# Semaphore waits around the per-head squares on the Activation engine and the evacuation of the recurrent half of the output projection into A

A Trainium2 kernel in raw Bass, reviewed for correctness before it was run.

## The reference

~~~python
import jax, jax.numpy as jnp
from jax import lax
import numpy as np
D_MODEL = 2048
BATCH = 1
SEQ = 512
DEPTH = 1
DEC_BATCH = 8
DEC_SEQ = 1
PAST_LEN = 2048
PAGE_SIZE = 128
D_ATT = D_MODEL // 2
D_LRU = D_MODEL - D_ATT
HEAD_DIM = 128
N_ATT_HEADS = D_ATT // HEAD_DIM
N_LRU_BLOCKS = 8
LRU_BLOCK = D_LRU // N_LRU_BLOCKS
CONV_W = 4
LRU_C = 8.0
D_FF = 4 * D_MODEL
Q_BLOCK = 128
D_IN_COLS = 3 * D_ATT + N_ATT_HEADS + 2 * D_LRU
EPS = 1e-6
NEG_INF = -1e30
kernel_name = 'hymba_rglru_fox_decode_step'
def rms_norm(x, g):
    xf = x.astype(jnp.float32)
    y = xf * lax.rsqrt(jnp.mean(xf * xf, axis=-1, keepdims=True) + EPS)
    return (y * g.astype(jnp.float32)).astype(x.dtype)
def causal_conv(x, buf, w, b):
    T = x.shape[1]
    xp = jnp.concatenate([buf.astype(x.dtype), x], axis=1)
    out = b
    for j in range(CONV_W):
        out = out + w[j] * xp[:, j:j + T]
    return out.astype(x.dtype), xp[:, T:]
def rg_lru(x, h0, wa, ba, wx, bx, lam):
    B, T, _ = x.shape
    xb = x.reshape(B, T, N_LRU_BLOCKS, LRU_BLOCK)
    r = jax.nn.sigmoid((jnp.einsum('btnc,ncd->btnd', xb, wa).reshape(B, T, D_LRU) + ba).astype(jnp.float32))
    i = jax.nn.sigmoid((jnp.einsum('btnc,ncd->btnd', xb, wx).reshape(B, T, D_LRU) + bx).astype(jnp.float32))
    log_a = -LRU_C * r * jax.nn.softplus(-lam.astype(jnp.float32))
    a = jnp.exp(log_a)
    b_in = jnp.sqrt(-jnp.expm1(2.0 * log_a)) * i * x.astype(jnp.float32)
    def step(h, ab):
        a_t, b_t = ab
        h = a_t * h + b_t
        return h, h
    h_T, hs = lax.scan(step, h0.astype(jnp.float32), (a.swapaxes(0, 1), b_in.swapaxes(0, 1)))
    return hs.swapaxes(0, 1).astype(x.dtype), h_T.astype(x.dtype)
def fox_block(q_blk, q_pos, Fq, k_all, v_all, Fk, k_pos):
    s = jnp.einsum('bqhd,bkhd->bhqk', q_blk.astype(jnp.float32), k_all.astype(jnp.float32)) * (HEAD_DIM ** -0.5)
    s = s + (Fq.transpose(0, 2, 1)[:, :, :, None] - Fk.transpose(0, 2, 1)[:, :, None, :])
    mask = k_pos[None, :] <= q_pos[:, None]
    s = jnp.where(mask[None, None], s, NEG_INF)
    p = jax.nn.softmax(s, axis=-1)
    return jnp.einsum('bhqk,bkhd->bqhd', p, v_all.astype(jnp.float32))
def forgetting_attention(q, k_all, v_all, logf_all, n_past):
    B, Tq = q.shape[0], q.shape[1]
    Tk = k_all.shape[1]
    F = jnp.cumsum(logf_all.astype(jnp.float32), axis=1)
    Fq = F[:, n_past:]
    k_pos = jnp.arange(Tk)
    q_pos = n_past + jnp.arange(Tq)
    qb = Q_BLOCK if Tq % Q_BLOCK == 0 else Tq
    nb = Tq // qb
    qs = q.reshape(B, nb, qb, N_ATT_HEADS, HEAD_DIM).swapaxes(0, 1)
    Fqs = Fq.reshape(B, nb, qb, N_ATT_HEADS).swapaxes(0, 1)
    qps = q_pos.reshape(nb, qb)
    out = lax.map(lambda a: fox_block(a[0], a[2], a[1], k_all, v_all, F, k_pos), (qs, Fqs, qps))
    return out.swapaxes(0, 1).reshape(B, Tq, D_ATT).astype(q.dtype)
def hybrid_layer(x, past_k, past_v, past_logf, conv_buf, h0,
                 g_mix, w_in, b_f, w_conv, b_conv, w_gate_a, b_gate_a, w_gate_x, b_gate_x,
                 lru_lambda, g_att_out, g_lru_out, w_out, g_ffn, w_up, w_down):
    B, T, _ = x.shape
    xn = rms_norm(x, g_mix)
    z = jnp.einsum('btd,dc->btc', xn, w_in)
    cuts = [D_ATT, 2 * D_ATT, 3 * D_ATT, 3 * D_ATT + N_ATT_HEADS, 3 * D_ATT + N_ATT_HEADS + D_LRU]
    q, k, v, f_logit, xl, gl = jnp.split(z, cuts, axis=-1)
    q = q.reshape(B, T, N_ATT_HEADS, HEAD_DIM)
    k = k.reshape(B, T, N_ATT_HEADS, HEAD_DIM)
    v = v.reshape(B, T, N_ATT_HEADS, HEAD_DIM)
    logf = jax.nn.log_sigmoid((f_logit + b_f).astype(jnp.float32)).astype(x.dtype)
    if past_k is None:
        n_past = 0
        k_all, v_all, logf_all = k, v, logf
    else:
        n_past = past_k.shape[1]
        k_all = jnp.concatenate([past_k.astype(k.dtype), k], axis=1)
        v_all = jnp.concatenate([past_v.astype(v.dtype), v], axis=1)
        logf_all = jnp.concatenate([past_logf.astype(logf.dtype), logf], axis=1)
    att = forgetting_attention(q, k_all, v_all, logf_all, n_past)
    xc, new_buf = causal_conv(xl, conv_buf, w_conv, b_conv)
    hs, h_T = rg_lru(xc, h0, w_gate_a, b_gate_a, w_gate_x, b_gate_x, lru_lambda)
    lru = jax.nn.gelu(gl) * hs
    mix = jnp.concatenate([rms_norm(att, g_att_out), rms_norm(lru, g_lru_out)], axis=-1)
    x = x + jnp.einsum('btc,cd->btd', mix, w_out)
    hf = jnp.einsum('btd,df->btf', rms_norm(x, g_ffn), w_up)
    x = x + jnp.einsum('btf,fd->btd', jnp.square(jax.nn.relu(hf)), w_down)
    return x, k, v, logf, new_buf, h_T
def setup_inputs(seed: int = 0) -> dict:
    key = jax.random.key(seed)
    ks = jax.random.split(key, 32)
    n_pages = PAST_LEN // PAGE_SIZE
    n_used = DEC_BATCH * n_pages
    n_pool = (n_used * 5) // 4
    f32 = jnp.float32
    def nrm(k, shape, scale):
        return jax.random.normal(k, shape, f32) * scale
    x_prompt = nrm(ks[0], (BATCH, SEQ, D_MODEL), 1.0)
    x_sample = nrm(ks[1], (DEC_BATCH, DEC_SEQ, D_MODEL), 1.0)
    cache_k = nrm(ks[2], (DEPTH, n_pool, PAGE_SIZE, N_ATT_HEADS, HEAD_DIM), 1.0)
    cache_v = nrm(ks[3], (DEPTH, n_pool, PAGE_SIZE, N_ATT_HEADS, HEAD_DIM), 1.0)
    cache_logf = jax.nn.log_sigmoid(3.0 + nrm(ks[4], (DEPTH, n_pool, PAGE_SIZE, N_ATT_HEADS), 0.5))
    state_conv = nrm(ks[5], (DEPTH, DEC_BATCH, CONV_W - 1, D_LRU), 1.0)
    state_h = nrm(ks[6], (DEPTH, DEC_BATCH, D_LRU), 0.5)
    page_table = jax.random.permutation(ks[7], n_pool)[:n_used].reshape(DEC_BATCH, n_pages).astype(jnp.int32)
    g_mix = 1.0 + nrm(ks[8], (DEPTH, D_MODEL), 0.02)
    w_in = nrm(ks[9], (DEPTH, D_MODEL, D_IN_COLS), D_MODEL ** -0.5)
    b_f = 3.0 + nrm(ks[10], (DEPTH, N_ATT_HEADS), 0.3)
    w_conv = nrm(ks[11], (DEPTH, CONV_W, D_LRU), CONV_W ** -0.5)
    b_conv = nrm(ks[12], (DEPTH, D_LRU), 0.02)
    w_gate_a = nrm(ks[13], (DEPTH, N_LRU_BLOCKS, LRU_BLOCK, LRU_BLOCK), LRU_BLOCK ** -0.5)
    b_gate_a = nrm(ks[14], (DEPTH, D_LRU), 0.02)
    w_gate_x = nrm(ks[15], (DEPTH, N_LRU_BLOCKS, LRU_BLOCK, LRU_BLOCK), LRU_BLOCK ** -0.5)
    b_gate_x = nrm(ks[16], (DEPTH, D_LRU), 0.02)
    a_c = jax.random.uniform(ks[17], (DEPTH, D_LRU), f32, 0.9, 0.999)
    s = a_c ** (1.0 / LRU_C)
    lru_lambda = jnp.log(s) - jnp.log1p(-s)
    g_att_out = 1.0 + nrm(ks[18], (DEPTH, D_ATT), 0.02)
    g_lru_out = 1.0 + nrm(ks[19], (DEPTH, D_LRU), 0.02)
    w_out = nrm(ks[20], (DEPTH, D_ATT + D_LRU, D_MODEL), (D_ATT + D_LRU) ** -0.5)
    g_ffn = 1.0 + nrm(ks[21], (DEPTH, D_MODEL), 0.02)
    w_up = nrm(ks[22], (DEPTH, D_MODEL, D_FF), D_MODEL ** -0.5)
    w_down = nrm(ks[23], (DEPTH, D_FF, D_MODEL), D_FF ** -0.5)
    g_final = 1.0 + nrm(ks[24], (D_MODEL,), 0.02)
    return {'x_prompt': x_prompt, 'x_sample': x_sample, 'cache_k': cache_k, 'cache_v': cache_v,
            'cache_logf': cache_logf, 'state_conv': state_conv, 'state_h': state_h,
            'page_table': page_table, 'g_mix': g_mix, 'w_in': w_in, 'b_f': b_f,
            'w_conv': w_conv, 'b_conv': b_conv, 'w_gate_a': w_gate_a, 'b_gate_a': b_gate_a,
            'w_gate_x': w_gate_x, 'b_gate_x': b_gate_x, 'lru_lambda': lru_lambda,
            'g_att_out': g_att_out, 'g_lru_out': g_lru_out, 'w_out': w_out, 'g_ffn': g_ffn,
            'w_up': w_up, 'w_down': w_down, 'g_final': g_final}
def reference(x_prompt, x_sample, cache_k, cache_v, cache_logf, state_conv, state_h, page_table,
              g_mix, w_in, b_f, w_conv, b_conv, w_gate_a, b_gate_a, w_gate_x, b_gate_x,
              lru_lambda, g_att_out, g_lru_out, w_out, g_ffn, w_up, w_down, g_final):
    n_pages = page_table.shape[1]
    past_len = n_pages * cache_k.shape[2]
    xp, xs = x_prompt, x_sample
    pk, pv, pf, pc, ph = [], [], [], [], []
    sk, sv, sf, sc, sh = [], [], [], [], []
    for l in range(DEPTH):
        w = (g_mix[l], w_in[l], b_f[l], w_conv[l], b_conv[l], w_gate_a[l], b_gate_a[l],
             w_gate_x[l], b_gate_x[l], lru_lambda[l], g_att_out[l], g_lru_out[l], w_out[l],
             g_ffn[l], w_up[l], w_down[l])
        zero_buf = jnp.zeros((xp.shape[0], CONV_W - 1, D_LRU), xp.dtype)
        zero_h = jnp.zeros((xp.shape[0], D_LRU), xp.dtype)
        xp, k1, v1, f1, c1, h1 = hybrid_layer(xp, None, None, None, zero_buf, zero_h, *w)
        dec_b = xs.shape[0]
        past_k = cache_k[l][page_table].reshape(dec_b, past_len, N_ATT_HEADS, HEAD_DIM)
        past_v = cache_v[l][page_table].reshape(dec_b, past_len, N_ATT_HEADS, HEAD_DIM)
        past_f = cache_logf[l][page_table].reshape(dec_b, past_len, N_ATT_HEADS)
        xs, k2, v2, f2, c2, h2 = hybrid_layer(xs, past_k, past_v, past_f, state_conv[l], state_h[l], *w)
        pk.append(k1); pv.append(v1); pf.append(f1); pc.append(c1); ph.append(h1)
        sk.append(k2); sv.append(v2); sf.append(f2); sc.append(c2); sh.append(h2)
    y_prompt = rms_norm(xp, g_final)
    y_sample = rms_norm(xs, g_final)
    return (y_prompt, y_sample,
            jnp.stack(pk), jnp.stack(pv), jnp.stack(pf), jnp.stack(pc), jnp.stack(ph),
            jnp.stack(sk), jnp.stack(sv), jnp.stack(sf), jnp.stack(sc), jnp.stack(sh))
_drawn_inputs = setup_inputs
def setup_inputs(seed=0):
    import zlib
    import numpy as np
    out = dict(_drawn_inputs(seed))
    spreads = {}
    factors = {'b_gate_a': 8.0,
     'b_gate_x': 7.28,
     'g_att_out': 5.419,
     'g_lru_out': 5.305,
     'g_ffn': 3.652,
     'g_final': 2.783}
    for name, (base, spread) in spreads.items():
        noise = np.random.default_rng([zlib.crc32(name.encode()), seed]).standard_normal(out[name].shape)
        drawn = base * np.exp(spread * noise) if base else spread * noise
        out[name] = __import__('jax').numpy.asarray(drawn.astype(out[name].dtype))
    for name, factor in factors.items():
        out[name] = (out[name] * factor).astype(out[name].dtype)
    return out
~~~

## The kernel before

This version failed with a data race:

~~~text
RaceCondition: Single-core race (core 0)
WRITE(A) without proper synchronization with prior op READ(A) which is Activation instruction #346, but this WRITE is only synchronized with Activation instructions through #345.
Prior Instruction I-3119 : ACT Activation wait:S[nsq_used]>=0 out=[dt.float32@XW_set:[[547, 128], [1, 520]]] in=[dt.float32@A_set+4160:[[8320, 128], [1, 520]], 0, 1, 0] func=ActivationFunctionType.Square  update:S[nsq_ready]++1
Current Instruction I-3124 : ACT Activation wait:S[xl_ready]>=17 out=[dt.float32@A_set+4160:[[8320, 128], [1, 520]]] in=[dt.float32@PS_set+1024:[[4096, 128], [512, 2], [1, 260]], 0, 1, 0] func=ActivationFunctionType.Copy  update:S[tile_out1]++1
~~~

Parts that the change does not touch are left out, as marked.

~~~python
from contextlib import ExitStack
import concourse.bass as bass
from concourse import mybir
F32 = mybir.dt.float32
F32R = mybir.dt.float32r
I32 = mybir.dt.int32
U32 = mybir.dt.uint32
ALU = mybir.AluOpType
ACT = mybir.ActivationFunctionType
AX = mybir.AxisListType
RED = bass.bass_isa.ReduceOp
P = 128
EPS = 1e-6
NEG = -1e30
LRU_C = 8.0
def hymba_step(nc, x_prompt, x_sample, cache_k, cache_v, cache_logf, state_conv, state_h, page_table,
               g_mix, w_in, b_f, w_conv, b_conv, w_gate_a, b_gate_a, w_gate_x, b_gate_x, lru_lambda,
               g_att_out, g_lru_out, w_out, g_ffn, w_up, w_down, g_final,
               y_prompt, y_sample, new_k_p, new_v_p, new_f_p, new_conv_p, new_h_p,
               new_k_s, new_v_s, new_f_s, new_conv_s, new_h_s):
    SEQ, D = x_prompt.shape[1], x_prompt.shape[2]
    NB = x_sample.shape[0]
    T = SEQ + NB
    HT = T // 2
    HB = SEQ - HT
    KD = D // P
    NH, HD = cache_k.shape[3], cache_k.shape[4]
    DA = NH * HD
    NL = (D - DA) // P
    NPG = page_table.shape[1]
    FF = w_up.shape[2]
    CW = w_conv.shape[1]
    TT = SEQ // P
    SCALE = float(HD) ** -0.5
    CH = 8
    NC = FF // P // CH
    NKS, NVS = 4, 4
    NHH = NH // 2
    VQ = P // NHH
# ... lines 40 to 46 left out
    COL_F, COL_X, COL_G = 3 * DA, 3 * DA + NH, 3 * DA + NH + NL * P
    U_Q, U_L = 1, 1 + NH
    U_O = U_L + 4 * NH
    U_F = U_O + KD
    U_A = U_O + CH
    T_F = U_O + 2 * KD
    UC = 2 * CH
    TC = CH + 2 * CH
    N_UNITS = U_F + NC * UC
    R_CONV, R_BCONV = 0, CW * NL
    R_BA, R_BX, R_LAM = R_BCONV + NL, R_BCONV + 2 * NL, R_BCONV + 3 * NL
    R_GATT, R_GLRU = R_LAM + NL, R_LAM + 2 * NL
    R_GMIX = R_GLRU + NL
    R_GFFN, R_GFIN = R_GMIX + KD, R_GMIX + 2 * KD
    assert R_GFIN + KD == P
    xT_spill = nc.dram_tensor("xT_spill", [P, KD, T], F32, kind="Internal").ap()
    with ExitStack() as ctx:
        def sb(name, shape, dt=F32, scope=ctx):
            return scope.enter_context(nc.sbuf_tensor(name, shape, dt))
        def sem(name):
            return ctx.enter_context(nc.semaphore(name))
        PS = ctx.enter_context(nc.psum_tensor("PS", [P, 8, 512], F32))
        A = sb("A", [P, KD, T])
        RAW = sb("RAW", [P, 2, 2048])
        WH = [sb(f"WH{s}", [P, 2048], F32R) for s in range(2)]
        WL = [sb(f"WL{s}", [P, 2048], F32R) for s in range(2)]
        ident = sb("ident", [P, P])
        ones = sb("ones", [P, P])
        PRM = sb("PRM", [P, P])
        first_scope, mix_scope, ffn_scope, x_scope = ExitStack(), ExitStack(), ExitStack(), ExitStack()
        XH = sb("XH", [P, KD, T], F32R, x_scope)
        XL = sb("XL", [P, KD, T], F32R, x_scope)
        loop_scope = ExitStack()
        PGT = sb("PGT", [1, NB * NPG], I32, loop_scope)
        SUF = sb("SUF", [P, NH, NB, NPG], scope=loop_scope)
        maskneg = sb("maskneg", [P, P], scope=loop_scope)
        FT = sb("FT", [P, TT, NH], scope=loop_scope)
        LS = sb("LS", [P, TT + 2, NH], scope=loop_scope)
        CPOS = sb("CPOS", [P, NL], scope=loop_scope)
        CNEG = sb("CNEG", [P, NL], scope=loop_scope)
        H0 = sb("H0", [P, NL, NB], scope=loop_scope)
        CST = sb("CST", [P, NL, NB * (CW - 1)], scope=loop_scope)
        XT = sb("XT", [P, TT, D], scope=first_scope)
        XS = sb("XS", [NB, D], scope=first_scope)
        PRW = sb("PRW", [P, P], scope=first_scope)
        XN0 = sb("XN0", [P, 2, T], scope=first_scope)
        RS0 = sb("RS0", [P, T], scope=first_scope)
        DG = sb("DG", [P, TT, P], scope=first_scope)
        DGS = sb("DGS", [NB, NB], scope=first_scope)
# ... lines 96 to 98 left out
        LG = sb("LG", [P, P, NH], scope=first_scope)
        LT = sb("LT", [P, NH, P], scope=first_scope)
        MT = sb("MT", [P, NH, P], scope=first_scope)
        SHW = sb("SHW", [NB, NL * P], scope=first_scope)
        SCW = sb("SCW", [NB * (CW - 1), NL * P], scope=first_scope)
        YH = sb("YH", [NH, T], scope=first_scope)
        IDX = sb("IDX", [P, 1], U32, first_scope)
        TOT = sb("TOT", [P, NH], scope=first_scope)
# ... lines 107 to 109 left out
        YF = sb("YF", [P, TT + 2, NH], scope=first_scope)
        Z0, Z1, Z2 = (sb(f"Z{n}", [P, TT + 2, NH], scope=first_scope) for n in range(3))
        BF = sb("BF", [NH, 1], scope=first_scope)
        first_scope.close()
        KR = sb("KR", [P, NKS, NH * HD], scope=mix_scope)
        VR = sb("VR", [P, NVS, NH * HD], scope=mix_scope)
        PP = sb("PP", [P, NH, NPG], scope=mix_scope)
        VOS = sb("VOS", [P, 2, HD], scope=mix_scope)
        DEN = sb("DEN", [P, NH, NB], scope=mix_scope)
        PVS = sb("PVS", [P, NH, NB], scope=mix_scope)
        QB = sb("QB", [P, NH * HD], scope=mix_scope)
        QCOL = sb("QCOL", [P, NH], scope=mix_scope)
        GW = sb("GW", [P, 2, P], scope=mix_scope)
# ... lines 123 to 126 left out
        PR = sb("PR", [P, 1280], scope=mix_scope)
        vT = PR[:, 0:SEQ]
        PT = sb("PT", [P, 1280], scope=mix_scope)
        XC = sb("XC", [P, T], scope=mix_scope)
        XW = sb("XW", [P, CW - 1 + SEQ + NB * CW], scope=mix_scope)
        SC = sb("SC", [P, NH, NPG], scope=mix_scope)
        SHF = sb("SHF", [P, NH, NPG], scope=mix_scope)
        KS = sb("KS", [P, NH, NB], scope=mix_scope)
        VS = sb("VS", [P, NH, NB], scope=mix_scope)
        MX = sb("MX", [P, NH, NB], scope=mix_scope)
        M8 = sb("M8", [P, NH], scope=mix_scope)
        MALL = sb("MALL", [P, NH], scope=mix_scope)
        NM = sb("NM", [P, TT], scope=mix_scope)
        NMS = sb("NMS", [P, TT], scope=mix_scope)
        SUMS = sb("SUMS", [P, TT], scope=mix_scope)
        RSUM = sb("RSUM", [P, TT], scope=mix_scope)
        HALL = sb("HALL", [P, 1 + NB, NL], scope=mix_scope)
        CVALL = sb("CVALL", [P, (1 + NB) * (CW - 1), NL], scope=mix_scope)
# ... lines 145 to 147 left out
        SSL, SSA, RSL, RSA, NMEAN, TA, TB = (kr[:, n * T:(n + 1) * T] for n in range(7))
        NSQ = [XW[:, 0:T], XC[:, 0:T]]
        NXR = 3
        XR = [vr[:, 2 * NH * HD + n * T:2 * NH * HD + (n + 1) * T] for n in range(NXR)]
        QS, MG, MQ = (QB[:, 512 + 64 * n:576 + 64 * n].rearrange("p (h b) -> p h b", h=NH) for n in range(3))
        KROW, VROW = VR[0:NB, 0, :], VR[0:NB, 1, :]
        SQ = sb("SQ", [P, 2, T], scope=ffn_scope)
        ACC = sb("ACC", [P, T], scope=ffn_scope)
        GA = sb("GA", [P, 2, T], scope=ffn_scope)
        RS = sb("RS", [P, T], scope=ffn_scope)
        RT = sb("RT", [P, 2, T], scope=ffn_scope)
        HF = sb("HF", [P, 2, T], scope=ffn_scope)
        MS = sb("MS", [P, TT + 1], scope=ffn_scope)
        RK = sb("RK", [P, TT + 1], scope=ffn_scope)
        HH = sb("HH", [P, CH, T], F32R, ffn_scope)
        HL = sb("HL", [P, CH, T], F32R, ffn_scope)
        ffn_scope.close()
        x_scope.close()
        YT = sb("YT", [P, TT, D])
        YS = sb("YS", [NB, D])
# ... lines 168 to 179 left out
        ss_done, root_ready = sem("ss_done"), sem("root_ready")
        xn_freed, nsq_ready, nsq_used, queries_saved = sem("xn_freed"), sem("nsq_ready"), sem("nsq_used"), sem("queries_saved")
        sample_hi, sample_lo, sample_ss = sem("sample_hi"), sem("sample_lo"), sem("sample_ss")
        xr_full, xr_used, x_final = [sem(f"xr_full{s}") for s in range(NXR)], sem("xr_used"), sem("x_final")
# ... lines 184 to 225 left out
        OUT_ORDER = [out_tile(u, m) for u in range(NH) for m in range(2)]
# ... lines 227 to 232 left out
        S_AT = [(4, 0), (4, 128), (5, 0), (6, 0)]
        P_AT = [0, 128, 384, 768]
        PT_BANK = [(4, 0), (5, 0), (6, 0), (6, 256)]
        PT_AT = [0, 512, 896, 1152]
        VALUES_AT = {(1, 21): 0, (2, 5): 2, (2, 21): 4, (3, 5): 6, (3, 21): 8}
        OLDER_AT = {(0, 5): 10, (0, 21): 12, (1, 3): 14}
        VO = PS[:, 7, 0:2 * HD]
        VO_COLS = PS[:, 7, 2 * HD:2 * HD + NH]
# ... lines 241 to 320 left out
                g = page(h, b)
                if not first or b >= NVS:
                    sp.wait_ge(v_used, NPG * h + b - NVS + 1)
                sp.dma_start(VR[:, b % NVS, :], v_pages[one(g), :, :].rearrange("a p f -> p (a f)"))\
                  .then_inc(v_full[b % NVS], 16)
            def page(i, b):
                return sp.value_load(PGT[0:1, one(i * NPG + b)], min_val=0, max_val=cache_k.shape[1] - 1)
            step(0, True, False, True)
            step(1, True, True, True, False)
            with sp.Fori(2, NB - 1) as i:
                step(i, True, True, True)
            step(NB - 1, True, True, False)
            step(NB, False, True, False)
            def residual(a):
                if a < NXR:
                    sp.wait_ge(v_used, NPG * NB)
                else:
                    sp.wait_ge(xr_used, a - NXR + 1)
                sp.dma_start(XR[a % NXR], xT_spill[:, OUT_ORDER[a], :]).then_inc(xr_full[a % NXR], 16)
            load_unit(U_O + 7, 0, out_cols(7))
            for a in range(NXR):
                residual(a)
            load_unit(U_A, 0, out_cols(CH))
            sp.wait_ge(tail_rows, 1)
            hr = (CW - 1) * NL
            sp.dma_start(new_h_p[0].rearrange("a (n q) -> (a n) q", q=P), QB[0:NL, 0:P]).then_inc(tail_out, 16)
            sp.dma_start(new_h_s[0].rearrange("a (n q) -> (a n) q", q=P), QB[NL:NL * (NB + 1), 0:P]).then_inc(tail_out, 16)
            cv_rows = new_conv_s[0].rearrange("b j (n q) -> (b j n) q", q=P)
            half = hr * (NB + 1) // 2
            sp.dma_start(new_conv_p[0].rearrange("b j (n q) -> (b j n) q", q=P), QB[0:hr, P:2 * P]).then_inc(tail_out, 16)
            sp.dma_start(cv_rows[0:half - hr, :], QB[hr:half, P:2 * P]).then_inc(tail_out, 16)
            sp.dma_start(cv_rows[half - hr:, :], QB[0:half, 2 * P:3 * P]).then_inc(tail_out, 16)
            load_unit(U_A + 1, 0, out_cols(CH + 1))
            residual(NXR)
            for m in range(1, CH - 1):
                load_unit(U_A + 1 + m, 0, out_cols(CH + 1 + m))
                for a in (2 * m + 2, 2 * m + 3):
                    residual(a)
                if m == 2:
                    sp.wait_ge(tail_ready, 1)
                    sp.dma_start(new_k_s[0, :, 0, :, :].rearrange("b h d -> b (h d)"), KROW).then_inc(tail_out, 16)
                    sp.dma_start(new_v_s[0, :, 0, :, :].rearrange("b h d -> b (h d)"), VROW).then_inc(tail_out, 16)
            with sp.Fori(0, NC) as c:
                with sp.Fori(0, CH // 2) as j:
                    load_unit(U_F, c * (UC // 2) + j, cols(w_up_v, P * (CH * c + 2 * j)))
                    load_unit(U_F + 1, c * (UC // 2) + j, cols(w_up_v, P * (CH * c + 2 * j + 1)))
                with sp.Fori(0, CH // 2) as j:
                    for s in range(2):
                        load_unit(U_F + CH + s, c * (UC // 2) + j,
                                  w_down_v[one(c), :, :, bass.ds(2 * P * (2 * j + s), 2 * P)].rearrange("a p k c -> p (a k) c"))
            for j in (0, 2, 1, 3):
                sp.wait_ge(y_scaled[j // 2], j % 2 + 1)
                sp.dma_start(y_prompt[0, j * P:(j + 1) * P, :], YT[:, j, :]).then_inc(y_out, 16)
            sp.wait_ge(y_scaled[0], 3)
            sp.dma_start(y_sample[:, 0, :], YS[:, :]).then_inc(y_out, 16)
            sp.wait_ge(y_out, (TT + 1) * 16)
            sp.wait_ge(logf_out, 2 * 16)
            sp.wait_ge(tail_out, 7 * 16)
            sp.wait_ge(k_out, NH * 16)
            sp.wait_ge(v_out, NH * 16)
        @block.gpsimd
        def _(pool):
            pool.memset(ident[:, :], 0.0).then_inc(consts_ready, 1)
            pool.memset(ones[:, :], 1.0).then_inc(consts_ready, 1)
            pool.memset(maskneg[:, :], 0.0).then_inc(consts_ready, 1)
            pool.wait_ge(consts_ready, 3)
            pool.affine_select(out=ident[:, :], in_=ident[:, :], compare_op=ALU.not_equal, fill=1.0, base=0,
                               pattern=[[-1, P]], channel_multiplier=1).then_inc(consts_ready, 1)
            pool.affine_select(out=maskneg[:, :], in_=maskneg[:, :], compare_op=ALU.is_ge, fill=NEG, base=0,
                               pattern=[[-1, P]], channel_multiplier=1).then_inc(consts_ready, 1)
            pool.wait_ge(x_t, KD)
            pool.wait_ge(xs_t, 1)
            pool.wait_ge(ss0_ready, 1)
            pool.affine_select(out=low[:, :], in_=ones[:, :], compare_op=ALU.is_gt, fill=0.0, base=0,
                               pattern=[[-1, P]], channel_multiplier=1).then_inc(masks_ready, 1)
            pool.affine_select(out=tri[:, :], in_=ones[:, :], compare_op=ALU.is_ge, fill=0.0, base=0,
                               pattern=[[1, P]], channel_multiplier=-1).then_inc(masks_ready, 1)
            later_v = later[:, :].rearrange("p (b n) -> p b n", b=NB)
            pool.wait_ge(masks_ready, 2)
            pool.affine_select(out=later_v, in_=low[:, :].rearrange("p (b n) -> p b n", b=NB), compare_op=ALU.is_gt,
                               fill=0.0, base=NPG, pattern=[[NPG, NB], [0, NPG]], channel_multiplier=-1)\
                .then_inc(masks_ready, 1)
            pool.dma_start(IDX[:, :], page_table.rearrange("b (n a) -> (b n) a", a=1).bitcast(U32)).then_inc(gather_in, 16)
            pool.wait_ge(gather_in, 16)
            pool.indirect_dma_start(LG[:, :, :].rearrange("p k h -> p (k h)"), None,
                                    cache_logf[0].rearrange("g k h -> g (k h)"),
                                    bass.IndirectOffsetOnAxis(ap=IDX[:, 0:1], axis=0)).then_inc(gather_in, 16)
            def load_keys(i, b):
                g = pool.value_load(PGT[0:1, one(i * NPG + b)], min_val=0, max_val=cache_k.shape[1] - 1)
                pool.dma_start(KR[:, b % NKS, :], k_pages[one(g), :, :].rearrange("a p f -> p (a f)")).then_inc(k_full[b % NKS], 16)
            def step(i, first, last):
                for m in range(NPG // 2):
                    def loads():
                        for b in (2 * m + 2, 2 * m + 3):
                            if last and b >= NPG:
                                continue
                            if not first or b >= NKS:
                                pool.wait_ge(k_scored, NPG * i + b - NKS + 1)
                            load_keys(i, b)
                    loads()
                    if m == 0:
                        pool.wait_ge(qb_ready, i + 1)
                    b = 2 * m + 1
                    pool.wait_ge(k_full[b % NKS], 16 * (NPG // NKS * i + b // NKS + 1))
                    pool.tensor_tensor(KR[:, b % NKS, :], KR[:, b % NKS, :], QB[:, :], ALU.mult).then_inc(pool_prod, 1)
                pool.wait_ge(m8_ready, i + 1)
                pool.sem_inc(m8_seen, 1)
                pool.partition_all_reduce(MALL[:, :], M8[:, :], P, RED.max).then_inc(mall_ready, 1)
            pool.wait_ge(cum_ready, 3)
            pool.wait_ge(state_ready, 2)
            pool.wait_ge(pgt_in, 16)
            load_keys(0, 0)
            load_keys(0, 1)
            step(0, True, False)
            with pool.Fori(1, NB - 1) as i:
                step(i, False, False)
            step(NB - 1, False, True)
            pool.wait_ge(k_scored, NPG * NB)
            pool.memset(SSL, 0.0)
            pool.memset(SSA, 0.0).then_inc(nsq_used, 1)
            pool.wait_ge(nsq_used, 1)
            for n in range(2 * NH):
                pool.wait_ge(nsq_ready, n + 1)
                if n and n != NH:
                    pool.wait_ge(nsq_used, n + 1)
                dst, w = (SSL, T) if n < NH else (SSA, SEQ)
                pool.tensor_tensor(dst[:, 0:w], dst[:, 0:w], NSQ[n % 2][:, 0:w], ALU.add).then_inc(nsq_used, 1)
            def accumulate(n):
                with pool.Fori(0, KD // 2) as j:
                    for s in range(2):
                        g = KD * n + 2 * j + s
                        pool.wait_ge(acc_sq, g + 1)
                        pool.wait_ge(acc_used, g + 2)
                        pool.tensor_tensor(ACC[:, :], ACC[:, :], SQ[:, s, :], ALU.add).then_inc(acc_used, 1)
            pool.wait_ge(merge_sub, 1)
            pool.wait_ge(v_used, NPG * NB)
            pool.wait_ge(tail_rows, 1)
            pool.wait_ge(logf_out, 2 * 16)
            pool.memset(ACC[:, :], 0.0).then_inc(acc_used, 2)
            accumulate(0)
            pool.wait_ge(tail_out, 7 * 16)
            pool.wait_ge(k_out, 16 * NH)
            pool.wait_ge(v_out, 16 * NH)
            accumulate(0)
            pool.wait_ge(ss_done, 3)
            pool.memset(ACC[:, :], 0.0).then_inc(acc_zero, 1)
            pool.wait_ge(acc_zero, 1)
            accumulate(1)
        @block.scalar
        def _(act):
            def split_hi(n, half, tiles=None, peeled=False):
                slot, w = at(n, half)
                act.wait_ge(raw_full[slot], 32 * (w + 1))
                if not peeled:
                    act.wait_ge(tile_done, 2 * w + slot - 1 if tiles is None else tiles)
                nc.scalar.activation(WH[slot][:, :], RAW[:, slot, :], ACT.Copy).then_inc(hi_done, 1)
            def tile_wait(n, half):
                slot, w = at(n, half)
                act.wait_ge(tile_done, 2 * w + slot + 1)
                return slot
            def root(g, dst, banks, tiles):
                act.wait_ge(ss_done, g)
                nc.scalar.activation(dst.rearrange("p (a t) -> p a t", a=2), PS[:, banks:banks + 2, 0:HT],
                                     ACT.Sqrt, scale=1.0 / (P * tiles), bias=EPS).then_inc(root_ready, 1)
            def head_hi(k):
                nc.scalar.activation(XH[:, k, 0:T if k >= NH else SEQ], A[:, k, 0:T if k >= NH else SEQ], ACT.Copy,
                                     scale=PRM[:, R_GATT + k:R_GATT + k + 1]).then_inc(xh_ready, 1)
            def head_square(n):
                k = (n + NH) % KD
                w = T if k >= NH else SEQ
                act.wait_ge(nsq_used, max(n - 1, 0))
                nc.scalar.activation(NSQ[n % 2][:, 0:w], A[:, k, 0:w], ACT.Square).then_inc(nsq_ready, 1)
            def lru_out(u):
                for m in range(2):
                    k = out_tile(u, m)
                    slot = tile_wait(U_O + 2 * u + m, 0)
                    act.wait_ge(xl_ready, KD + (k + NH) % KD + 1)
                    if k < NH:
                        act.wait_ge(queries_saved, 1)
                    nc.scalar.activation(A[:, k, :].rearrange("p (c t) -> p c t", c=2), pair_view(slot), ACT.Copy)\
                        .then_inc(tile_out[slot], 1)
            scratch = XL[:, 0:4, 0:512]
            act.wait_ge(ss0_clear, 1)
            nc.scalar.activation(RK0[:, :], MS0[:, :], ACT.Sqrt)
            act.drain()
            act.wait_ge(xs_in, 16)
            nc.scalar.activation(scratch[0:NB], XS[:, :].rearrange("p (a n) -> p a n", a=4), ACT.Square,
                                 accum_out=MS0[0:NB, TT:TT + 1])
            for j in range(TT):
                act.wait_ge(x_in[j], 16)
                act.drain()
                ins = nc.scalar.activation(scratch, XT[:, j, :].rearrange("p (a n) -> p a n", a=4), ACT.Square,
                                           accum_out=MS0[:, j:j + 1])
            ins.then_inc(ss0_ready, 1)
            act.wait_ge(xs_t, 1)
            nc.scalar.activation(A[:, :, SEQ:T], PS[:, 6, 0:KD * NB].rearrange("p (k b) -> p k b", k=KD), ACT.Copy)\
                .then_inc(xs_ready, 1)
            act.wait_ge(table_t, 1)
            nc.scalar.activation(PRM[:, :], PS[:, 7, 0:P], ACT.Copy).then_inc(table_ready, 1)
            act.wait_ge(ms0_ready, 1)
            nc.scalar.activation(RK0[:, :], MS0[:, :], ACT.Sqrt).then_inc(root0_ready, 1)
            for c in (2, 3):
                act.wait_ge(x_t, KD - 4 + c + 1)
                nc.scalar.activation(x_rows(TT - 1, c), PS[:, c, :].rearrange("p (k t) -> p k t", k=4), ACT.Copy)\
                    .then_inc(x_ready[0], 1)
            split_hi(0, 0, peeled=True)
            act.wait_ge(rs0_ps, 1)
            nc.scalar.activation(RS0[:, 0:SEQ], PS[:, 7, :], ACT.Copy)
            nc.scalar.activation(RS0[:, SEQ:T], PS[:, 6, KD * NB:(KD + 1) * NB], ACT.Copy).then_inc(rs0_ready, 1)
            split_hi(1, 0, peeled=True)
            for k in range(KD):
                act.wait_ge(xn_ready, k + 1)
                nc.scalar.activation(XH[:, k, :], XN0[:, k % 2, :], ACT.Copy).then_inc(xh_ready, 1)
            def query_out(n, half, k):
                slot = tile_wait(n, half)
                nc.scalar.activation(A[:, one(k), :].rearrange("p a (c t) -> p (a c) t", c=2),
                                     pair_view(slot), ACT.Copy).then_inc(tile_out[slot], 1)
            split_hi(U_Q + 1, 0)
            act.wait_ge(spilled, 16)
            query_out(U_Q, 0, 0)
            split_hi(U_Q + 2, 0)
            act.wait_ge(absneg_ready, 1)
            nc.scalar.activation(Z1[:, :, :], Z0[:, :, :], ACT.Exp).then_inc(expneg_ready, 1)
            query_out(U_Q + 1, 0, 1)
            with act.Fori(0, NH // 2 - 2) as j:
                for s in range(2):
                    split_hi(U_Q + 3 + s, j)
                    query_out(U_Q + 2 + s, j, 2 * j + s + 2)
            for g in range(2):
                act.wait_ge(past_t, g + 1)
                nc.scalar.activation(LT[:, 4 * g:4 * g + 4, :], PS[:, 4 + g, :], ACT.Copy).then_inc(past_ready, 1)
            split_hi(U_L - 1, 0)
            query_out(U_L - 2, 0, NH - 2)
            for g in range(2):
                act.wait_ge(suf_ps, g + 1)
                nc.scalar.activation(SUF[:, 4 * g:4 * g + 4, :, :], PS[:, 4 + g, :].rearrange("p (h b n) -> p h b n", h=4, b=NB),
                                     ACT.Copy).then_inc(cum_ready, 1)
            act.wait_ge(cum_ps, 1)
            nc.scalar.activation(FT[:, :, :], PS[:, 6, 0:TT * NH].rearrange("p (j h) -> p j h", j=TT), ACT.Copy,
                                 scale=-1.0 / SCALE).then_inc(cum_ready, 1)
            split_hi(U_L, 0)
            query_out(U_L - 1, 0, NH - 1)
            act.wait_ge(state_ready, 2)
            def gates(h, after_sigmoids, between):
                act.wait_ge(gates_ps, h + 1)
                ba, bx = PRM[:, one(R_BA + h)], PRM[:, one(R_BX + h)]
                nc.scalar.activation(PR[:, 0:SEQ], PS[:, 4, :], ACT.Sigmoid, bias=ba)
                nc.scalar.activation(PR[:, SEQ:T], PS[:, 6, 0:NB], ACT.Sigmoid, bias=ba)
                nc.scalar.activation(PR[:, T:T + SEQ], PS[:, 5, :], ACT.Sigmoid, bias=bx)
                nc.scalar.activation(PR[:, T + SEQ:2 * T], PS[:, 6, NB:2 * NB], ACT.Sigmoid, bias=bx).then_inc(sig_done, 1)
                after_sigmoids()
                act.wait_ge(sig_done, h + 1)
                nc.scalar.activation(PT[:, 0:T], PR[:, 0:T], ACT.Tanh, scale=CPOS[:, one(h)])
                nc.scalar.activation(PR[:, 0:T], PR[:, 0:T], ACT.Exp, scale=CNEG[:, one(h)]).then_inc(decay_done, 1)
                between()
                act.wait_ge(ratio_ready, h + 1)
                nc.scalar.activation(PT[:, 0:T], PT[:, 0:T], ACT.Sqrt).then_inc(root_done, 1)
            def probabilities(h):
                act.wait_ge(shifted, h + 1)
                nc.scalar.activation(PP[:, :, :], SHF[:, :, :], ACT.Exp).then_inc(pp_ready, 1)
            def softmax(h):
                act.wait_ge(nm_ready, h + 1)
                for t in range(TT):
                    bank, c = S_AT[t]
                    n = (t + 1) * P
                    ins = nc.scalar.activation(PR[:, P_AT[t]:P_AT[t] + n], PS[:, bank, c:c + n], ACT.Exp,
                                               scale=SCALE, bias=NMS[:, t:t + 1], accum_out=SUMS[:, t:t + 1])
                ins.then_inc(exp_done, 1)
            def transposed(h):
                for n, (c0, c1, bank) in enumerate(((0, 512, 4), (512, 896, 5), (896, 1280, 6))):
                    act.wait_ge(pt_ps, 3 * h + n + 1)
                    nc.scalar.activation(PT[:, c0:c1], PS[:, bank, 0:c1 - c0], ACT.Copy).then_inc(pt_ready, 1)
            def attended(h):
                act.wait_ge(att_ps, h + 1)
                nc.scalar.activation(A[:, one(h), 0:SEQ].rearrange("p a t -> p (a t)"), PS[:, 4, :], ACT.Copy)\
                    .then_inc(att_ready, 1)
            def values_out(h):
                act.wait_ge(v_used, NPG * (h + 1))
                nc.scalar.activation(VOS[:, :, :], VO.rearrange("p (a d) -> p a d", a=2), ACT.Copy).then_inc(vo_saved, 1)
            def values_in_place(h):
                act.wait_ge(vo_cols, h + 1)
                nc.scalar.activation(PVS[:, :, h] if isinstance(h, int) else PVS[:, :, one(h)].rearrange("p h a -> p (h a)"),
                                     VO_COLS, ACT.Copy).then_inc(pvs_ready, 1)
            def rows_out(full, dst, samples, i):
                nc.scalar.activation(dst[:, 0:HT], PS[:, 2 * full, 0:HT], ACT.Copy)
                nc.scalar.activation(dst[:, HT:SEQ], PS[:, 2 * full + 1, 0:HB], ACT.Copy)
                nc.scalar.activation(samples[:, one(i), :].rearrange("p a b -> p (a b)"), PS[:, 2 * full + 1, HB:HT], ACT.Copy)\
                    .then_inc(tile_out[full], 1)
            def step(i, head, prev, older=True, final=False):
                def broadcast_query():
                    if head:
                        act.wait_ge(qb_ps, i + 1)
                        if prev:
                            act.wait_ge(k_scored, NPG * i)
                        nc.scalar.activation(QB[:, :].rearrange("p (a n) -> p a n", a=2), PS[:, 4:6, :], ACT.Copy,
                                             scale=SCALE).then_inc(qb_ready, 1)
                def next_hi():
                    if head:
                        split_hi(U_L + 1, 2 * i)
                if prev:
                    gates(i - 1, next_hi, broadcast_query)
                else:
                    next_hi()
                    broadcast_query()
                if head:
                    slot = tile_wait(U_L, 2 * i)
                    split_hi(U_L + 2, 2 * i)
                if prev and older:
                    values_out(i - 2)
                if prev:
                    probabilities(i - 1)
                if head:
                    if prev:
                        act.wait_ge(s_done, i)
                    rows_out(slot, kT, KS, i)
                if prev and older:
                    values_in_place(i - 2)
                if prev:
                    softmax(i - 1)
                if prev:
                    transposed(i - 1)
                if head:
                    rows_out(tile_wait(U_L + 1, 2 * i), vT, VS, i)
                    split_hi(U_L + 3, 2 * i)
                if prev:
                    attended(i - 1)
                if head:
                    slot = tile_wait(U_L + 2, 2 * i)
                    if prev:
                        act.wait_ge(lru_done, i)
                    W3 = CW - 1
                    nc.scalar.activation(XW[:, W3:W3 + HT], PS[:, 2 * slot, 0:HT], ACT.Copy)
                    nc.scalar.activation(XW[:, W3 + HT:W3 + SEQ], PS[:, 2 * slot + 1, 0:HB], ACT.Copy)
                    nc.scalar.activation(XW[:, W3 + SEQ:].rearrange("p (b j) -> p b j", j=CW)[:, :, W3],
                                         PS[:, 2 * slot + 1, HB:HT], ACT.Copy).then_inc(tile_out[slot], 1)
                    split_hi(U_L + 4, 2 * i)
                    for tr, tok, ready, stored, bank, dst in ((ktr_ps, ktok, ktok_ready, k_out, 5, new_k_p),
                                                              (vtr_ps, vtok[:, :, :], vtok_ready, v_out, 6, new_v_p)):
                        act.wait_ge(tr, i + 1)
                        if prev:
                            act.wait_ge(stored, 16 * i)
                        nc.scalar.activation(tok, PS[:, bank, :].rearrange("p (j d) -> p j d", j=TT), ACT.Copy)\
                            .then_inc(ready, 1)
                        act.wait_ge(ready, i + 1)
                        act.dma_start(dst[0, 0, :, one(i), :].rearrange("(j p) a d -> p j (a d)", p=P), tok)\
                            .then_inc(stored, 16)
                    if final:
                        act.wait_ge(xn_freed, 1)
# ... lines 669 to 679 left out
            def out_hi(u):
                split_hi(U_O + u, 0, U_O + max(2 * (u - 1), 0))
            gates(NH - 1, lambda: out_hi(1), lambda: None)
            act.wait_ge(lru_done, NL)
# ... lines 684 to 811 left out
        def _(dve):
            V = nc.vector
# ... lines 814 to 941 left out
            def recurrence(h, meanwhile):
                R, I, TH, U = PR[:, 0:T], PR[:, T:2 * T], PT[:, 0:T], XW[:, CW - 1:CW - 1 + T]
# ... lines 944 to 1035 left out
            def last_scores(i):
# ... lines 1037 to 1039 left out
                dve.drain()
                V.tensor_reduce(M8[:, :], SC[:, :, :], AX.X, ALU.max).then_inc(m8_ready, 1)
            def diagonal(h):
                V.tensor_tensor(PT[:, 0:SEQ].rearrange("p (j k) -> p j k", j=TT), ident[:, :].unsqueeze(1).to_broadcast([P, TT, P]),
# ... lines 1044 to 1046 left out
            def row_maxima(h):
                dve.wait_ge(s_done, h + 1)
                for t in range(TT):
                    bank, c = S_AT[t]
                    V.tensor_reduce(NM[:, t:t + 1], PS[:, bank, c:c + (t + 1) * P], AX.X, ALU.max, negate=True)
                dve.drain()
                V.tensor_scalar(NMS[:, :], NM[:, :], SCALE, None, ALU.mult).then_inc(nm_ready, 1)
# ... lines 1054 to 1106 left out
            dve.drain()
            V.tensor_tensor(MM, MX[:, :, :], SN, ALU.max)
            dve.drain()
            V.tensor_tensor(E1, MX[:, :, :], MM, ALU.subtract)
# ... lines 1111 to 1173 left out
            def up(c, j, first=False):
                for s in range(2):
# ... lines 1176 to 1180 left out
                    V.scalar_tensor_tensor(RT[:, s, :].rearrange("p (a t) -> p a t", a=2), pair_view(slot), 0.0,
                                           RS[:, :].rearrange("p (a t) -> p a t", a=2), ALU.max, ALU.mult)\
                        .then_inc(tile_out[slot], 1)
                    dve.wait_ge(h_ready, CH * c + 2 * j + s + 1)
# ... lines 1185 to 1226 left out
        def _(pe):
# ... lines 1228 to 1413 left out
            def lru_sums():
                pe.wait_ge(merge_in, 2)
                pe.wait_ge(tail_rows, 1)
                pe.wait_ge(nsq_used, NH + 1)
                norm_sums(SSL, 4)
            def sample_rows():
# ... lines 1420 to 1425 left out
            def att_sums():
                pe.wait_ge(tail_ready, 1)
                pe.wait_ge(nsq_used, 2 * NH + 1)
                pe.wait_ge(sample_ss, 1)
                norm_sums(SSA, 4)
# ... lines 1431 to 1587 left out
_INS = ['x_prompt', 'x_sample', 'cache_k', 'cache_v', 'cache_logf', 'state_conv', 'state_h', 'page_table',
        'g_mix', 'w_in', 'b_f', 'w_conv', 'b_conv', 'w_gate_a', 'b_gate_a', 'w_gate_x', 'b_gate_x', 'lru_lambda',
        'g_att_out', 'g_lru_out', 'w_out', 'g_ffn', 'w_up', 'w_down', 'g_final']
def kernel(**inputs):
# ... lines 1592 to 1595 left out
    B, S, D = a['x_prompt'].shape
    NB, S1 = a['x_sample'].shape[:2]
    L, _, _, H, HD = a['cache_k'].shape
# ... lines 1599 to 1603 left out
    args = [nc.dram_tensor(f"in_{n}", a[n].shape, mybir.dt.from_np(a[n].dtype), kind="ExternalInput").ap() for n in _INS]
    args += [nc.dram_tensor(f"out_{i}", s, F32, kind="ExternalOutput").ap() for i, s in enumerate(outs)]
# ... lines 1606 to 1609 left out
~~~

## The change

The change orders the reuse of `A[:, k, :]` and of the two square buffers `NSQ` in the mixing tail. Before `lru_out` overwrites a head's slice of `A`, it now waits until `head_square` has finished reading that slice. `head_square` also waits for the Pool add that consumed the same `NSQ` slot two steps earlier, and the first two squares need no such wait.

~~~diff
--- before.py
+++ after.py
@@ -487,15 +487,17 @@
                                      scale=PRM[:, R_GATT + k:R_GATT + k + 1]).then_inc(xh_ready, 1)
             def head_square(n):
                 k = (n + NH) % KD
                 w = T if k >= NH else SEQ
-                act.wait_ge(nsq_used, max(n - 1, 0))
+                if n > 1:
+                    act.wait_ge(nsq_used, n)
                 nc.scalar.activation(NSQ[n % 2][:, 0:w], A[:, k, 0:w], ACT.Square).then_inc(nsq_ready, 1)
             def lru_out(u):
                 for m in range(2):
                     k = out_tile(u, m)
                     slot = tile_wait(U_O + 2 * u + m, 0)
                     act.wait_ge(xl_ready, KD + (k + NH) % KD + 1)
+                    act.wait_ge(nsq_ready, (k + NH) % KD + 1)
                     if k < NH:
                         act.wait_ge(queries_saved, 1)
                     nc.scalar.activation(A[:, k, :].rearrange("p (c t) -> p c t", c=2), pair_view(slot), ACT.Copy)\
                         .then_inc(tile_out[slot], 1)
~~~

## The check

The check is the build for the chip, then a run in the instruction-level simulator with its race detector on. The run must end, and the outputs must be finite and agree with the reference within bounds. The ways it can end:

A. it passes
B. a data race: two accesses to the same memory (SBUF, PSUM or DRAM) that nothing orders, a PSUM bank conflict among them
C. a semaphore race: a wait that different increments can meet, or an increment or clear that is not ordered with a wait and can change what the wait sees
D. deadlock or hang: instructions wait on each other for ever, whether the build finds the cycle, the simulator stops, or the run times out
E. NaN or inf turns up in an output or on the way
F. wrong values: finite, but they differ from the reference by more than the check allows
G. a read of memory that was never written or still holds another tile's data, or an access out of bounds
H. the build refuses the kernel: no space, an operand or instruction that the hardware rules do not allow, or a check of the builder such as low-precision accumulation
I. the chip stops the program with an error

## The review, before the run

**The reported conflict on A.** `head_square(n)` reads `A[:, k]` with `k = (n + NH) % KD`. `lru_out` now has `act.wait_ge(nsq_ready, (k + NH) % KD + 1)`. With NH = 8 and KD = 16 the map is its own inverse. For k = 8, n is 0 and the wait is 1; for k = 0, n is 8 and the wait is 9. The reported pair (element offset 4160 = 8 × 520) is now ordered. `head_hi` and the XL computation were already covered by `xl_ready`.

**NSQ reuse.** The memset of `SSA` brings `nsq_used` to 1, and Pool add n brings it to n + 2. Square n rewrites slot n % 2, so add n - 2 must be done, which is value n. The new wait is exactly n; the old `n - 1` was one short. Squares 0 and 1 have no earlier add to wait for. The earlier users of `XW` and `XC` are behind `act.wait_ge(lru_done, NL)`.

**Deadlock in that ring.** Square n needs add n - 2, which needs only square n - 2. Pool reaches the ring after `k_scored` 128, from the decode loop. The new wait in `lru_out` could hang only if the square came later in ACT order. The message places `head_square(0)` before the first `lru_out`. A later square would read overwritten data, so that order is improbable, though the lines that call them are not shown.

**Consumers of the sums.** `lru_sums` waits for NH + 1 = 9, which add 7 supplies. `att_sums` waits for 2·NH + 1 = 17, which add 15 supplies. Add 8 skips its self-wait because it starts on `SSA`, whose memset is covered by `nsq_used >= 1`. All are correct.

**Residual buffers.** `residual(a)` waits for `xr_used >= a - 2`, the release of tile a - 3 in the three-slot ring. The SP loop issues 3 + 1 + 12 = 16 of them. Correct.

**Pool accumulation after the ring: least trusted.** The program runs `accumulate(0)`, then the waits on `tail_out`, `k_out` and `v_out`, then `accumulate(0)` again, and only then `pool.wait_ge(ss_done, 3)`.

- One call makes 16 adds of `SQ` into `ACC`. The memset gives `acc_used` 2, so the first call ends at 18.
- `accumulate(1)` starts at g = 16 and waits for `acc_used >= 18` and `acc_sq >= 17`. The numbering therefore fits exactly one call with 0.
- The second call repeats g = 0..15. Its waits, `acc_sq >= 1..16` and `acc_used >= 2..17`, were all met by the first call, so they hold nothing back.
- The last self-wait of the first call is `acc_used >= 17`, which covers adds 0..14. The second call's first add reads and writes `ACC` with no wait for add 15.
- The three DMA waits between the calls concern earlier output copies. They do not order Pool against add 15.
- The detector does flag unordered accesses on a single engine: the earlier message is ACT against ACT.
- The reader that turns `ACC` into the FFN norm would naturally start at 18. Pool would still be rewriting `ACC` then, because `ss_done >= 3` is awaited only after the second call.

Without a race detector the values would also suffer. Each `SQ` slot would be added eight more times, so tiles 14 and 15 count nine times and the sum of squares roughly doubles. The race should stop the run first.

This path lies after the point where the previous version stopped, so that run says nothing about it. The change does not touch it.

**Other points.** No shape, dtype, allocation or PSUM target changes, so build and bounds risks are small. Full-width operands of `lru_out` are as before. Overlays of the FFN tensors on `KR` depend on hidden lines and are a second source of doubt of the same kind.

Chances: A 7%, B 81%, C 2%, D 4%, E 1%, F 3%, G 1%, H 1%, I 0%.

Forecast: B.

## The result

The version failed with a data race.

~~~text
RaceCondition: Single-core race (core 0)
READ(ACC) without proper synchronization with prior op WRITE(ACC) which is Pool instruction #266, but this READ is only synchronized with Pool instructions through #265.
Prior Instruction I-2549 :  PL TensorTensor wait:S[acc_used]>=R[Pool_tmp_2546] out=[dt.float32@ACC_set:[[520, 128], [1, 520]]] in=[dt.float32@ACC_set:[[520, 128], [1, 520]], dt.float32@SQ_set+520:[[1040, 128], [1, 520]]] op=AluOpType.add  update:S[acc_used]++1
Current Instruction I-2568 :  PL TensorTensor wait:S[acc_used]>=R[Pool_tmp_2565] out=[dt.float32@ACC_set:[[520, 128], [1, 520]]] in=[dt.float32@ACC_set:[[520, 128], [1, 520]], dt.float32@SQ_set:[[1040, 128], [1, 520]]] op=AluOpType.add  update:S[acc_used]++1
~~~

## The repair

A later version passed the same check. Against the failing version:

~~~diff
--- before.py
+++ after.py
@@ -439,35 +439,35 @@
             pool.memset(SSL, 0.0)
             pool.memset(SSA, 0.0).then_inc(nsq_used, 1)
             pool.wait_ge(nsq_used, 1)
             for n in range(2 * NH):
                 pool.wait_ge(nsq_ready, n + 1)
                 if n and n != NH:
                     pool.wait_ge(nsq_used, n + 1)
                 dst, w = (SSL, T) if n < NH else (SSA, SEQ)
                 pool.tensor_tensor(dst[:, 0:w], dst[:, 0:w], NSQ[n % 2][:, 0:w], ALU.add).then_inc(nsq_used, 1)
-            def accumulate(n):
-                with pool.Fori(0, KD // 2) as j:
+            def accumulate(n, j0=0):
+                with pool.Fori(j0, KD // 2 if n or j0 else KD // 2 - 2) as j:
                     for s in range(2):
                         g = KD * n + 2 * j + s
                         pool.wait_ge(acc_sq, g + 1)
                         pool.wait_ge(acc_used, g + 2)
                         pool.tensor_tensor(ACC[:, :], ACC[:, :], SQ[:, s, :], ALU.add).then_inc(acc_used, 1)
             pool.wait_ge(merge_sub, 1)
             pool.wait_ge(v_used, NPG * NB)
             pool.wait_ge(tail_rows, 1)
             pool.wait_ge(logf_out, 2 * 16)
             pool.memset(ACC[:, :], 0.0).then_inc(acc_used, 2)
             accumulate(0)
             pool.wait_ge(tail_out, 7 * 16)
             pool.wait_ge(k_out, 16 * NH)
             pool.wait_ge(v_out, 16 * NH)
-            accumulate(0)
+            accumulate(0, KD // 2 - 2)
             pool.wait_ge(ss_done, 3)
             pool.memset(ACC[:, :], 0.0).then_inc(acc_zero, 1)
             pool.wait_ge(acc_zero, 1)
             accumulate(1)
         @block.scalar
         def _(act):
             def split_hi(n, half, tiles=None, peeled=False):
                 slot, w = at(n, half)
                 act.wait_ge(raw_full[slot], 32 * (w + 1))
~~~

## Which parts matter

Each of these was run through the same check:

- only the part of the repair at lines 448 to 449 (from `def accumulate(n):`) of the failing version: failed with a data race, as before

## Why

**The fault.** The Pool block calls `accumulate(0)` twice. Both calls are already in the version before the change, and the change does not touch them. The helper derives its waits from the loop index, `g = KD * n + 2 * j + s`, so two calls with n = 0 produce the same waits.

**First call.** `pool.memset(ACC[:, :], 0.0).then_inc(acc_used, 2)` sets the count to 2. Each add raises it by one, so it stands at g + 3 after add g. The wait `acc_used >= g + 2` therefore says exactly that add g - 1 is done. With KD = 16 the call runs g = 0..15 and ends at 18. Its last wait, for add 15, is 17, which covers adds up to 14.

**Second call.** Its waits run `acc_sq >= 1..16` and `acc_used >= 2..17`. The first call has waited for all of these values, so none of them can say that add 15 is done. The three waits between the calls, on `tail_out`, `k_out` and `v_out`, do not count Pool adds. The second call's first add reads `ACC` with Pool ordered only through add 14.

**The message.** The prior instruction reads `SQ_set+520`, which is s = 1, and writes `ACC`. The current one reads `SQ_set`, which is s = 0, and has a higher instruction number, so it belongs to a later loop. It cannot be the loop of `accumulate(1)`, because a memset of `ACC` and the wait on `acc_zero` come before that one. The pair is add 15 of the first call and add 0 of the second. Being one instruction short, #266 against #265, agrees with the arithmetic.

**Further along (not run).** Two full calls would leave `acc_used` at 34. The waits of the second call (2..17) would order none of its adds after one another. The waits of `accumulate(1)`, 18..33, would be met in advance as well. Any other wait on `acc_used` after that would see a count 16 too high. The sum left in `ACC` would be wrong too, since the second call adds `SQ` slots sixteen more times.

**The repair.** Two places work together:

- `def accumulate(n, j0=0):` with its new `Fori` bounds ends the first call at `KD // 2 - 2` = 6, which is g = 0..11. `acc_used` then stands at 14.
- `accumulate(0, KD // 2 - 2)` runs j = 6 and 7, which is g = 12..15. Its first wait is 14, exactly the completion of add 11.

The 16 adds are now one sequence ending at 18, where `accumulate(1)` starts. This cures the fault and does not merely silence the check: each add is ordered after its predecessor and each tile is added once.

The run of a part confirms that the definition alone is not enough. With it, both calls run g = 0..11. The last wait of the first call is 13, which covers add 10, and the second call starts again at 2. Add 11 is left uncovered and adds 12..15 never run. The call line alone was not run; with the old one-argument `accumulate` it would be a Python error.

**The change under review.** Its two waits have nothing to do with this fault. The repair leaves them in place and that version passes, so they are sufficient there.

**Not settled.** The writers of `SQ` and the readers of `ACC` are left out, so the exact wrong values are unknown. Deleting the second call and running the first in full was not run. Nothing printed shows whether the last four adds need the three DMA waits before them.

## On a chip

Very likely, by the code: the second pass adds whatever the `SQ` slots then hold into `ACC` sixteen more times and drives `acc_used` 16 too high, so later waits on it can pass early and the norm's sum can be wrong, or be read while it changes; the readers of `ACC` are not printed. Whether the reported read of `ACC` would itself be stale is less certain: the GPSIMD engine reference in the Trainium skill says consecutive Pool instructions are no barrier between cores, but these adds stay within each core's own partitions.

## The review in hindsight

The review was right in letter and place. The step that decided it was writing out the second call's waits, `acc_used >= 2..17`, against a count the first call had already taken to 18. It then noted that the first call's last wait, 17, stops at add 14. It also dismissed the three DMA waits between the calls as giving no order on Pool, and read from the earlier message that the detector judges accesses within one engine.

There are two small flaws. "Each `SQ` slot would be added eight more times, so tiles 14 and 15 count nine times" is stated as fact, although it needs `SQ` to stay unwritten during the second call, and the writer of `SQ` is not printed. The review also stopped its count at the second call: carried on to 34, it shows that the `acc_used` waits of `accumulate(1)` order none of its adds either.

## What to carry to other kernels

When a helper computes its wait values from a loop index and is called more than once on the same counting semaphore, write down the count at the end of each call and the first wait of the next. On a semaphore that only counts up, a wait for a value that an earlier wait on the same engine already covered orders nothing new, even between instructions of that engine. When a loop is split in two, the first part's end and the second part's start must change together: the new definition without the new call still raced. A change that removes one reported race says nothing about code beyond it, so count that code too.
